# A change to a kernel

A Trainium2 kernel in Tile. Each change is traced through the code before it is run; then its result is given, and at the end why.

## The inputs

From the reference program:

~~~python
D_MODEL = 1024
BATCH = 1
SEQ = 256
DEPTH = 1
GRID_W = 64
CTX_LEN = 256
EPS = 1e-6
S5_WIDTH = D_MODEL
S5_GROUP = 16
S5_GROUPS = S5_WIDTH // S5_GROUP
S5_STATE = 64
S5_DT_MIN = 1e-3
S5_DT_MAX = 1e-1
SSD_WIDTH = 2 * D_MODEL
SSD_HEADDIM = 64
SSD_HEADS = SSD_WIDTH // SSD_HEADDIM
SSD_GROUPS = 8
SSD_HPG = SSD_HEADS // SSD_GROUPS
SSD_STATE = 128
SSD_CONV = 5
SSD_CHUNK = 128
SSD_CONV_DIM = SSD_WIDTH + 2 * SSD_GROUPS * SSD_STATE
SSD_DT_MIN = 1e-3
SSD_DT_MAX = 1e-1
IN_STATE_COLS = S5_WIDTH + SSD_CONV_DIM + 2 * SSD_HEADS
IN_COLS = IN_STATE_COLS + SSD_WIDTH + 2 * D_MODEL
IN_SPLITS = (S5_WIDTH, S5_WIDTH + SSD_CONV_DIM, IN_STATE_COLS, IN_STATE_COLS + SSD_WIDTH, IN_STATE_COLS + SSD_WIDTH + D_MODEL)
N_EXPERTS = 32
TOP_K = 4
D_EXPERT = D_MODEL
SWIGLU_ALPHA = 1.702
SWIGLU_LIMIT = 7.0
MOE_BLOCK = 128
kernel_name = 'hybrid_s5_ssd_moe_dit_block'
~~~

The reference program's inputs, by name, type and shape:

~~~text
x: float32 [1, 256, 1024]
c: float32 [1, 1024]
ctx: float32 [1, 256, 1024]
c_ctx: float32 [1024]
ada_w: float32 [1, 1024, 6144]
ada_b: float32 [1, 6144]
norm_mix_w: float32 [1, 1024]
w_in: float32 [1, 1024, 9280]
s5_lam_re: float32 [1, 2, 64, 64]
s5_lam_im: float32 [1, 2, 64, 64]
s5_log_dt: float32 [1, 2, 64]
s5_b_re: float32 [1, 2, 64, 64, 16]
s5_b_im: float32 [1, 2, 64, 64, 16]
s5_c_re: float32 [1, 2, 64, 16, 64]
s5_c_im: float32 [1, 2, 64, 16, 64]
s5_d: float32 [1, 1024]
s5_glu_w: float32 [1, 1024, 1024]
s5_glu_b: float32 [1, 1024]
ssd_conv_w: float32 [1, 5, 4096]
ssd_conv_b: float32 [1, 4096]
ssd_dt_bias: float32 [1, 2, 32]
ssd_a_log: float32 [1, 2, 32]
ssd_d: float32 [1, 32]
ssd_norm_w: float32 [1, 2048]
w_branch_a: float32 [1, 1024, 1024]
w_branch_b: float32 [1, 2048, 1024]
w_out: float32 [1, 1024, 1024]
norm_ffn_w: float32 [1, 1024]
router_w: float32 [1, 1024, 32]
router_b: float32 [1, 32]
moe_w_gate: float32 [1, 32, 1024, 1024]
moe_b_gate: float32 [1, 32, 1024]
moe_w_up: float32 [1, 32, 1024, 1024]
moe_b_up: float32 [1, 32, 1024]
moe_w_down: float32 [1, 32, 1024, 1024]
moe_b_down: float32 [1, 32, 1024]
final_norm_w: float32 [1024]
~~~

## The kernel

This version passes the check below. Parts that the changes do not touch are left out, as marked.

~~~python
import math
from contextlib import ExitStack
import concourse.bass as bass
import concourse.tile as tile
from concourse import mybir
from concourse.masks import make_identity
F32 = mybir.dt.float32
F32R = mybir.dt.float32r
BF16 = mybir.dt.bfloat16
I32 = mybir.dt.int32
U32 = mybir.dt.uint32
AF = mybir.ActivationFunctionType
ALU = mybir.AluOpType
ET = mybir.EngineType
PSUM = bass.MemoryType.PSUM
DRAM = bass.MemoryType.DRAM
P = 128
D = 1024
KD = D // P
NTOK = 256
EPS = 1e-6
NE = 32
NG = 8
CAP = 64
NBW = 11, 6
NW, NH, NL = 4, 3, 3
LOOK = 2
S5POS = 0, 1, 3, 5
PRIO = dict(gemm=-1, conv=-1, out=0, decay=0, vgen=0, states=0, wgen=0, tables=0, other=-1)
PACE = dict(out=1, decay=1, vgen=1, states=1, wgen=1, tables=1)
NEAR = 100
def bcast(ap, axis, n):
    a = ap.unsqueeze(axis)
    shape = list(a.shape)
    shape[axis] = n
    return a.to_broadcast(shape)
def build(tc, I, out, dbg=None, upto=99):
# ... lines 38 to 42 left out
    const = es.enter_context(tc.tile_pool(name="const", bufs=1))
    dram = es.enter_context(tc.tile_pool(name="dram", bufs=1, space=DRAM))
    ident = const.tile([P, P], F32, name="ident")
    make_identity(nc, ident)
    ones = const.tile([P, P], F32, name="ones")
    pool.memset(ones, 1.0)
    def tri(name, base, cm, step, t=None):
        t = const.tile([P, P], F32, name=name) if t is None else t
        pool.affine_select(out=t, in_=ones, compare_op=ALU.is_ge, fill=0.0, base=base,
                           pattern=[[step, P]], channel_multiplier=cm)
        return t
    triUL = const.tile([P, 2, P], F32, name="triUL")
# ... lines 55 to 58 left out
    epsc = const.tile([P, 1], F32, name="epsc")
    dve.memset(epsc, EPS)
    halfpi = const.tile([P, 1], F32, name="halfpi")
    dve.memset(halfpi, math.pi / 2)
    md = dram.tile([2, 4, 512], F32, name="md")
    def modrow(dst, v):
        act.dma_start(dst, md.rearrange("h j n -> (h j) n")[2 * v:2 * v + 2].rearrange("a n -> (a n)").partition_broadcast(P))
    late = ExitStack()
    L = late.enter_context(tc.tile_pool(name="late", bufs=1))
    W = late.enter_context(tc.tile_pool(name="wstream", bufs=NW))
    H = late.enter_context(tc.tile_pool(name="whi", bufs=NH))
    ps = late.enter_context(tc.tile_pool(name="ps", bufs=1, space=PSUM))
    front = ExitStack()
    F = front.enter_context(tc.tile_pool(name="front", bufs=1, side="right"))
    def mm_ps(name="mm"):
        return ps.tile([P, 512], F32, tag="mm", name=name, bufs=2)
    def aux_ps(name="aux"):
        return ps.tile([P, 512], F32, tag="aux", name=name, bufs=2)
    def s5_ps(name="s5"):
        return ps.tile([P, 512], F32, tag="s5", name=name, bufs=2)
    def y_ps(name="yps"):
        return ps.tile([P, 512], F32, tag=name, name=name, bufs=1)
    cc = F.tile([P, 2, KD], F32, name="cc")
    sp.dma_start(cc, I["ccol"])
    xall = [F.tile([P, D], F32, tag=("R", "et", "rt", "et")[t], name="xall", bufs=1 + t % 2) for t in range(4)]
    for t in range(4):
        act.dma_start(xall[t], (I["xp"], I["ctx"])[t // 2][t % 2 * P:t % 2 * P + P, :])
    s5p = F.tile([P, 3, 64], F32, tag="cv3", name="s5p", bufs=2)
    sp.dma_start(s5p, I["s5p"])
    def param(shape, src, name):
        t = F.tile(shape, F32, name=name)
        pool.dma_start(t, src)
        return t
    adab1 = param([P, 16], I["adab1"], "adab1")
    nmw = param([P, KD], I["nmw"], "nmw")
    wdt = F.tile([P, KD, 64], F32, tag="cv0", name="wdt", bufs=2)
    pool.dma_start(wdt, I["wdt"])
    arow = F.tile([P, 64], F32, tag="cv1", name="arow", bufs=2)
    pool.dma_start(arow, I["alog"].partition_broadcast(P))
    dtb = F.tile([P, 64], F32, tag="cv2", name="dtb", bufs=2)
# ... lines 99 to 105 left out
    s5b = L.tile([P, 2, 64, 16], F32, tag="l8a", name="s5b")
    pool.dma_start(s5b, I["s5b"])
    sil = F.tile([P, 2, KD], F32, name="sil")
    act.activation(sil, cc, AF.Silu)
    scl = F.tile([P, KD, 32], F32, name="scl")
    dve.tensor_copy(scl[:, :, 0:16], bcast(sil[:, 0, :], 2, 16))
    dve.tensor_copy(scl[:, :, 16:32], bcast(sil[:, 1, :], 2, 16))
    ss = F.tile([P, 4], F32, name="ss")
    for t in range(4):
        junk = F.tile([P, D], F32, tag="xw1", name="junk")
        act.activation(junk, xall[t], AF.Square, accum_out=ss[:, t:t + 1])
    rstd = F.tile([P, 4], F32, name="rstd")
    act.activation(rstd, ss, AF.Sqrt, scale=1.0 / D, bias=epsc)
# ... lines 119 to 121 left out
    xT = L.tile([P, KD, 512], F32, tag="ybT", name="xT")
# ... lines 123 to 128 left out
    def s5_discretise():
        lr, li, ld = s5p[:, 0, :], s5p[:, 1, :], s5p[:, 2, :]
        n = [0]
        both = F.tile([P, 32, 64], F32, tag="Y", name="s5small")
        E, small = both[:, 0:18].rearrange("p (a k) g -> p a k g", a=2), both[:, 18:32]
        def t():
            n[0] += 1
            return small[:, n[0] - 1, :]
# ... lines 137 to 145 left out
        act.activation(th, x, AF.Tanh, scale=0.5)
        r8 = F.tile([P, 64], F32, name="r8")
        act.activation(r8, x, AF.Exp, scale=8.0)
        MAGIC = 12582912.0
# ... lines 150 to 160 left out
        act.activation(sn, y, AF.Sin, scale=0.5)
        act.activation(ab, y, AF.Abs, scale=0.5)
        act.activation(cs, ab, AF.Sin, scale=-1.0, bias=halfpi)
        em = ex
        mask = F.tile([P, 64], I32, tag="rot", name="s5mask", bufs=2)
# ... lines 166 to 192 left out
        fri = F.tile([P, 2, 64], F32, tag="adab", name="s5f")
# ... lines 194 to 204 left out
        tw = F.tile([P, 4, 64], F32, tag="dg", name="s5tw")
        def cmul(o0, o1, a0, a1, b, nb):
            w = tw[:, :nb, :]
            ar, ai = E[:, 0, a0:a1, :], E[:, 1, a0:a1, :]
            br, bi = bcast(E[:, 0, b, :], 1, nb), bcast(E[:, 1, b, :], 1, nb)
            dve.tensor_mul(w, ai, bi)
            dve.tensor_mul(E[:, 0, o0:o1, :], ar, br)
            dve.tensor_sub(E[:, 0, o0:o1, :], E[:, 0, o0:o1, :], w)
            dve.tensor_mul(w, ai, br)
            dve.tensor_mul(E[:, 1, o0:o1, :], ar, bi)
            dve.tensor_add(E[:, 1, o0:o1, :], E[:, 1, o0:o1, :], w)
# ... lines 216 to 218 left out
        EP = L.tile([P, 2, 9, 64], F32, name="EP")
        pool.tensor_copy(EP[0:64], E[0:64])
        pool.tensor_copy(EP[64:128], E[64:128, :, ::-1, :])
        root = F.tile([P, 2, 64], F32, name="root")
# ... lines 223 to 244 left out
    s5["Bb"] = F.tile([P, 2, 66, 16], F32, name="Bb")
    pool.memset(s5["Bb"][:, :, 64:66, :], 0.0)
    def matvec(pe, dst, wt, c, k):
        for j in range(4):
            pe.matmul(dst[32 * j:32 * j + 32, c * P:(c + 1) * P], scl[:, k], wt[:, j * P:(j + 1) * P], start=(k == 0), stop=(k == KD - 1))
    def ada_tile(n):
        n %= NW + NH + NL
        if n < NW:
            return W.tile([P, 512], F32, tag="w", name="ada")
        return H.tile([P, 512], F32, tag="hl"[n >= NW + NH], name="ada", bufs=NH if n < NW + NH else NL)
    uh = [L.tile([P, 4, 512], F32R, tag=f"uh{i}", name=f"uh{i}") for i in range(2)]
    ul = [L.tile([P, 4, 512], F32R, tag=f"ul{i}", name=f"ul{i}") for i in range(2)]
    modc = F.tile([P, 2, 2, KD], F32, name="modc")
    sc1 = F.tile([P, 2, KD], F32, name="sc1")
    m1, m1t = aux_ps(), aux_ps()
    for c in range(4):
# ... lines 261 to 264 left out
        r1 = F.tile([P, P], F32, tag="us", name="r1")
# ... lines 266 to 271 left out
        for k in (2 * c, 2 * c + 1):
# ... lines 273 to 278 left out
            dve.tensor_tensor(l_, xT[:, k], h_.bitcast(F32), op=ALU.subtract)
    def mm3(out, a, b, first, last):
        pe.matmul(out, a[0], b[0], start=first, stop=False)
        pe.matmul(out, a[0], b[1], start=False, stop=False)
        pe.matmul(out, a[1], b[0], start=False, stop=last)
    def split(src, lo):
        w = W.tile([P, 512], F32, tag="w", name="w")
        sp.dma_start(w, src)
        hi = H.tile([P, 512], F32R, tag="h", name="hi")
        act.copy(hi, w)
        low = H.tile([P, 512], F32R, tag="l", name="low", bufs=NL)
        lo.tensor_tensor(low, w, hi.bitcast(F32), op=ALU.subtract)
        return hi, low
    U_dram = [dram.tile([P, 8, 64], F32, name=f"U{ct}") for ct in range(8)]
    def column(src, x, n, lo):
        pt = mm_ps()
        nk = src.shape[1]
        for k in range(nk):
            kk = k % 4
            if kk == 0:
                w = split(src[:, k:k + 4].rearrange("p k c -> p (k c)"), lo)
            mm3(pt[:, 0:n], [a[:, kk * P:(kk + 1) * P] for a in w], x(k), k == 0, k == nk - 1)
        return pt
    def ux(n):
        return lambda k: (uh[k // 4][:, k % 4, 0:n], ul[k // 4][:, k % 4, 0:n])
    id16 = F.tile([P, 16], F32, name="id16")
# ... lines 305 to 307 left out
    def ssd_dt():
        act.activation(arow, arow, AF.Exp)
        wdh = H.tile([P, KD, 64], F32R, tag="h", name="wdh")
        act.copy(wdh, wdt)
        wdl = H.tile([P, KD, 64], F32R, tag="l", name="wdl", bufs=NL)
# ... lines 313 to 316 left out
        dtr = F.tile([64, 512], F32, tag="Ut", name="dtr")
# ... lines 318 to 322 left out
        dtt = F.tile([P, 4, 4, 64], F32, tag="et", name="dtt", bufs=2)
        dtt = [dtt[:, i] for i in range(4)] + [F.tile([P, 4, 64], F32, tag="xtok", name="dtq")]
        def tt():
            n[0] += 1
            return dtt[n[0]]
# ... lines 328 to 330 left out
        act.activation(e, e, AF.Exp, scale=-1.0)
# ... lines 332 to 340 left out
        dt = F.tile([P, 4, 64], F32, tag="dg", name="dt")
        dve.scalar_tensor_tensor(dt, q, 2.0, x, op0=ALU.mult, op1=ALU.add)
        dtA = F.tile([P, 4, 64], F32, tag="Cn", name="dtA")
# ... lines 344 to 351 left out
        arows = F.tile([64, 256], F32, tag="us", name="arows")
        act.copy(arows, pr[0:64, 0:256])
        acd = dram.tile([64, 256], F32, name="acd")
        act.dma_start(acd, arows)
        lnd = F.tile([P, 2, 64], F32, name="lnd")
        act.activation(lnd, dt[:, 0:2], AF.Ln)
        acs = F.tile([P, 2, 64], F32, name="acs")
# ... lines 359 to 370 left out
        wend = F.tile([P, 8, 32], F32, name="wend")
# ... lines 372 to 375 left out
    ybT = L.tile([P, 16, 256], F32, tag="ybT", name="ybT")
    gate = {}
    def mixers():
        plan = Plan(nc)
        pe, dve, act, pool, sp = plan.pe, plan.dve, plan.act, plan.pool, plan.sp
        tile_, mark, slot = plan.tile, plan.mark, plan.slot
# ... lines 382 to 384 left out
        def add(kind, src, n, *who):
            cols.append((kind, src, n, who))
# ... lines 387 to 398 left out
        def gemm():
            blocks = [(i, k) for i, c in enumerate(cols) for k in range(0, KD, 4)]
            seq, raw, cut = blocks, {}, {}
            def load(b):
                raw[b] = tile_(W, [P, 512], F32, "w", NW)
                i, k = b
                sp.dma_start(raw[b], cols[i][1][:, k:k + 4].rearrange("p k c -> p (k c)"))
            def parts_of(b):
                w = raw.pop(b)
                yield "act", w, slot("h", NH)
                hi = tile_(H, [P, 512], F32R, "h", NH)
                act.copy(hi, w)
                lo = dve if plan.clock["dve"] + 600 < plan.clock["pool"] + 1200 else pool
                yield lo.name, hi, slot("l", NL)
                low = tile_(H, [P, 512], F32R, "l", NL)
                lo.tensor_tensor(low, w, hi.bitcast(F32), op=ALU.subtract)
                cut[b] = hi, low
            for b in seq[:NW]:
                yield "sp",
                load(b)
            for b in seq[:LOOK]:
                yield from parts_of(b)
            for n, b in enumerate(seq):
                if n + LOOK < len(seq):
                    yield from parts_of(seq[n + LOOK])
                i, k = b
                kind, src, w_, who = cols[i]
                if k == 0:
                    if i >= 2:
                        yield "pe", ("free", i - 2)
                    acc[i] = tile_(ps, [P, 512], F32, "mm", 2, True)
                pt = acc[i][:, 0:w_]
                yield "pe", cut[b][0], cut[b][1]
                w = cut.pop(b)
                for kk in range(4):
                    a = [x[:, kk * P:(kk + 1) * P] for x in w]
                    x = ux(w_)(k + kk)
                    pe.matmul(pt, a[0], x[0], start=(k + kk == 0), stop=False)
                    pe.matmul(pt, a[0], x[1], start=False, stop=False)
                    pe.matmul(pt, a[1], x[0], start=False, stop=(k + kk == KD - 1))
                if k:
                    mark(("col", i))
                plan.at("gemm", n / len(seq))
                if n + NW < len(seq):
                    yield "sp", slot("w", NW)
                    load(seq[n + NW])
        def take(*who):
            i = where[who]
            return i, acc[i], ("col", i)
# ... lines 448 to 477 left out
        def sigmoids():
            for v in range(2):
                n = 4 - 2 * v
                tags = [(F, "et")] * 2 if v == 0 else [(L, "xl")] * 2 + [(L, "mb")] * 2
                for m in range(8):
                    yield "act", ("col", where["gate", v, m]), ("out", NG - 1), AF.Sigmoid
                    if m % n == 0:
                        t_ = tile_(tags[m // n][0], [P, n, 256], F32, tags[m // n][1], 2)
                    i, pt, _ = take("gate", v, m)
                    gate[v, m] = t_[:, m % n]
                    act.activation(gate[v, m], pt[:, 0:256], AF.Sigmoid)
                    mark(("free", i))
# ... lines 490 to 502 left out
        def outer(dst, a, b, negate, name):
            shape = list(dst.shape[2:])
            t1 = tile_(F, [P] + shape, F32, name, 1)
            ee, cc_ = [bcast(x, 3, shape[2]) for x in a], [bcast(x, 2, shape[1]) for x in b]
            dve.tensor_mul(t1, ee[1], cc_[1])
            yield "dve",
            dve.tensor_mul(dst[:, 0], ee[0], cc_[0])
            yield "dve",
            dve.tensor_sub(dst[:, 0], dst[:, 0], t1)
            yield "dve",
            t2 = tile_(F, [P] + shape, F32, name, 1)
            dve.tensor_mul(t2, ee[1], cc_[0])
            yield "dve",
            dve.tensor_mul(dst[:, 1], ee[0], cc_[1])
            yield "dve",
            if negate:
                dve.scalar_tensor_tensor(dst[:, 1], dst[:, 1], -1.0, t2, op0=ALU.mult, op1=ALU.subtract)
            else:
                dve.tensor_add(dst[:, 1], dst[:, 1], t2)
        Vs, Ss = {}, {}
        ys = []
        def vgen():
            for n in range(16):
                g0 = 4 * n
                plan.at("vgen", n / 16)
                if n:
                    yield "dve", ("turned", n - 1)
                V = tile_(F, [P, 2, 4, 16, 8], F32, "V", 1)
                yield "dve",
                yield from outer(V, [Bb[:, ri, g0:g0 + 4, :] for ri in range(2)],
                                 [EP[:, ri, 7::-1, g0:g0 + 4].rearrange("p t g -> p g t") for ri in range(2)], False, "vtv")
                Vs[n] = V
                mark(("V", n))
        tabs = {}
        def tables():
            for qt in range(4):
# ... lines 539 to 541 left out
                T = tile_(F, [P, 2, 16, 34], F32, "T")
                R = tile_(F, [P, 16, 64], F32, "R")
# ... lines 544 to 566 left out
        def states():
            for qt in range(4):
                yield "dve", ("T", qt)
                T, R = tabs.pop(qt)
                Y = tile_(F, [P, 2, 16, 64], F32, "Y")
# ... lines 572 to 619 left out
                S = tile_(L, [P, 2, 16, 32], F32, "l4a")
# ... lines 621 to 633 left out
        def outputs():
            for qt in range(4):
# ... lines 636 to 645 left out
                sd = dram.tile([16, 4, 4, 240], F32, name=f"strip{qt}")
# ... lines 647 to 681 left out
                def apply(b):
                    yield "pe", ("S", qt)
                    for ri in range(2):
                        for j in range(4):
                            pe.matmul(yb[32 * j:32 * j + 32, b * P:(b + 1) * P], Ss[qt][:, ri, 4 * j + b],
                                      Wts[b][:, ri, j].rearrange("p t h -> p (t h)"),
                                      start=(b == 0 and ri == 0), stop=False, skip_group_check=True)
# ... lines 689 to 729 left out
        cv = {}
        def conv(first):
            for n in range(first, 4 * NG, 2):
                g, i = n // 4, n % 4
# ... lines 734 to 751 left out
        def gates_z():
            for g in range(NG):
                for i in range(2):
                    yield ("act", ("col", where["ssd", g, 4 + i]), AF.Silu) + ((("out", g - 2),) if g > 1 else ())
                    if i == 0:
                        zt = cv[g, 4] = tile_(F, [P, 2, 256], F32, "zt", 2)
                    c, pt, _ = take("ssd", g, 4 + i)
                    act.activation(zt[:, i, :], pt[:, 0:256], AF.Silu)
                    mark(("free", c))
                mark(("z", g))
# ... lines 762 to 783 left out
        def aux():
            return tile_(ps, [P, 512], F32, "aux", 2, True)
        def ssd():
            for g in range(NG):
                plan.at("out", g / NG)
                h4 = slice(4 * g, 4 * g + 4)
                def scale(dst, src, i):
                    dve.tensor_tensor(dst.rearrange("p a (h c) -> p a h c", h=4), src.rearrange("p a (h c) -> p a h c", h=4),
                                      bcast(wend[:, i:i + 2, h4], 3, 64), op=ALU.mult)
                def tokens(s_):
                    px = aux()
                    for c_ in range(2):
                        for i in range(2):
                            pe.transpose(px[:, c_ * 256 + i * P:c_ * 256 + (i + 1) * P], cv[g, i][:, s_, c_ * P:(c_ + 1) * P], ident)
                    return px.rearrange("p (c x) -> p c x", c=2)
# ... lines 799 to 806 left out
                BT = cv[g, 2]
# ... lines 808 to 814 left out
                CT = cv[g, 3]
# ... lines 816 to 846 left out
                for d_ in range(2):
# ... lines 848 to 853 left out
                    for m_ in range(2):
                        yield "pe", et, rt, pv
                        for i in range(2):
                            for c_ in range(2):
                                cl = slice(c_ * P, (c_ + 1) * P)
                                for hh in range(2):
# ... lines 860 to 862 left out
                                    else:
                                        lhs, rhs = pv[:, d_, (c_ if d_ == 0 else 1 - c_), 64 * h:64 * h + 64], rt[:, h, cl]
                                    pe.matmul(py[64 * hh:64 * hh + 64, i * 256 + c_ * P:i * 256 + (c_ + 1) * P], lhs, rhs,
                                              start=(d_ == 0 and m_ == 0 and i == 0 and c_ == 0), stop=(d_ == 1 and m_ == 1),
                                              skip_group_check=True)
                    mark(("used", 2 * g + d_))
                yield "dve", py
                yv = tile_(L, [P, 2, 256], F32, "mb", 2)
                for i in range(2):
                    dve.scalar_tensor_tensor(yv[:, i], cv[g, i][:, 0], ssdd[:, 2 * g + i:2 * g + i + 1], py[:, i * 256:(i + 1) * 256],
                                             op0=ALU.mult, op1=ALU.add)
                yield "dve", ("z", g)
# ... lines 875 to 884 left out
                rs = tile_(F, [P, 2], F32, "rs", 2)
                act.activation(rs, pn[:, 0:2], AF.Sqrt, scale=1.0 / 256, bias=epsc)
                yield "dve", rs
                dve.reciprocal(rs, rs)
# ... lines 889 to 898 left out
        plan.add(gemm(), "gemm")
        for first in range(2):
            plan.add(conv(first), "conv")
        plan.add(inputs(), "other")
        plan.add(modulations(), "other")
# ... lines 904 to 911 left out
        plan.run()
        return plan, ys[0]
    ssd_dt()
    for q4 in range(4):
# ... lines 916 to 921 left out
    def parts(name, tags, src):
        if len(tags) > 1:
            h_, l_ = (L.tile([P, 8, 256], F32R, tag=tags[i], name=name + "hl"[i]) for i in range(2))
        else:
            both = L.tile([P, 2, 8, 256], F32R, tag=tags[0], name=name)
            h_, l_ = both[:, 0], both[:, 1]
        for i in range(4):
            o = slice(2 * i, 2 * i + 2)
            act.copy(h_[:, o], src[:, o])
            dve.tensor_tensor(l_[:, o], src[:, o], h_[:, o].bitcast(F32), op=ALU.subtract)
        return lambda k: (h_[:, k], l_[:, k])
    yx = parts("y", ("uh0", "uh1"), yT)
    yah = L.tile([P, 8, 256], F32R, tag="ul0", name="yah")
    yal = L.tile([P, 8, 256], F32R, tag="ul1", name="yal")
    for m in range(8):
        pt = column(I["glu"][m], yx, 256, lo_late)
        sg = F.tile([P, 256], F32, tag=("us", "Ut")[m % 2], name="sg")
        act.activation(sg, pt[:, 0:256], AF.Sigmoid, bias=glub[:, m:m + 1])
        dve.tensor_mul(sg, yT[:, m], sg)
        act.copy(yah[:, m], sg)
        dve.tensor_tensor(yal[:, m], sg, yah[:, m].bitcast(F32), op=ALU.subtract)
    mT = L.tile([P, 8, 256], F32, tag="l8a", name="mT")
# ... lines 944 to 949 left out
    keep = es.enter_context(tc.tile_pool(name="keep", bufs=1, side="right", reuse_waits="tile"))
    h2 = keep.tile([P, 2, D], F32, name="h2")
    bst = [keep.tile([96, D], BF16, name=f"bst{i}") for i in range(3)]
    oneh = keep.tile([96, NE], BF16, name="oneh")
    for s_ in range(3):
        dve.tensor_copy(oneh[32 * s_:32 * s_ + 32, :], ident[32 * s_:32 * s_ + 32, 32 * s_:32 * s_ + 32])
    for i in range(3):
        bt = L.tile([96, D], F32, tag="bt", name="mbias")
# ... lines 958 to 966 left out
    BW = es.enter_context(tc.tile_pool(name="moew", bufs=NBW[0], side="right", reuse_waits="tile"))
# ... lines 968 to 975 left out
    gm = L.tile([P, D], F32, tag="l4a", name="gm")
    modrow(gm, 0)
    for h in range(4):
        wt = [split(I["wo"][h][:, 2 * i:2 * i + 2].rearrange("p k c -> p (k c)"), lo_late) for i in range(4)]
        hs = slice(256 * h, 256 * h + 256)
        xlat = L.tile([P, 2, 256], F32, tag="xl", name="xlat", bufs=2)
# ... lines 982 to 992 left out
    M = es.enter_context(tc.tile_pool(name="moe", bufs=1, reuse_waits="tile"))
    experts.more = es.enter_context(tc.tile_pool(name="moew2", bufs=NBW[1], reuse_waits="tile"))
    moe(tc, I, out, dbg, M, BW, ident, ones, triUs, epsc, modrow, h2, oneh, bst, experts)
    es.close()
LOG = None
class Plan:
    SETS = {AF.Silu: 1, AF.Exp: 2, AF.Sqrt: 3, AF.Sigmoid: 4, AF.Gelu_apprx_tanh: 5}
    def __init__(self, nc):
        self.clock = dict.fromkeys(("pe", "dve", "act", "pool", "sp", "dma"), 0.0)
        self.ready, self.used, self.slots, self.psum = {}, {}, {}, set()
        self.last, self.table, self.streams, self.writer, self.pos = 0.0, 0, [], {}, {}
        self.pe, self.dve, self.act, self.pool, self.sp = (
            Planned(self, name, eng) for name, eng in
            (("pe", nc.tensor), ("dve", nc.vector), ("act", nc.scalar), ("pool", nc.gpsimd), ("sp", nc.sync)))
    def tile(self, pool, shape, dt, tag, bufs=1, psum=False):
        t = pool.tile(shape, dt, tag=tag, name=tag, bufs=bufs)
        self.ready[t.name] = self.slot(tag, bufs)
        self.slots.setdefault(tag, []).append(t.name)
        if psum:
            self.psum.add(t.name)
        return t
    def slot(self, tag, bufs):
        of = self.slots.get(tag, [])
        return self.used.get(of[-bufs], 0.0) if len(of) >= bufs else 0.0
    def mark(self, name):
        self.ready[name] = self.last
    def add(self, stream, prio):
        self.streams.append((prio, stream))
    def when(self, step):
        eng, *needs = step
        t = self.clock[eng]
        for n in needs:
            if isinstance(n, (int, float)):
                t = max(t, n)
            elif isinstance(n, tuple):
                if n not in self.ready:
                    return None
                t = max(t, self.ready[n])
            elif isinstance(n, AF):
                t += 1300 * (self.SETS.get(n, self.table) != self.table)
            else:
                t = max(t, self.ready.get(key(n), 0.0))
        return t
    def run(self):
        live = []
        for name, gen in self.streams:
            step = next(gen, None)
            if step is not None:
                live.append([name, gen, step])
        while live:
            times = [self.when(e[2]) for e in live]
            first = min(t for t in times if t is not None)
            eng = live[times.index(first)][2][0]
            among = [e for e, t in zip(live, times) if t is not None and t <= first + NEAR and e[2][0] == eng]
            e = min(among, key=self.rank)
            e[2] = next(e[1], None)
            if e[2] is None:
                live.remove(e)
    def at(self, name, fraction):
        self.pos[name] = fraction
    def rank(self, e):
        name = e[0]
        return PRIO[name] + PACE.get(name, 0) * (self.pos.get(name, 0) - self.pos.get("gemm", 0))
def key(x):
    return getattr(x, "tensor", x).name
class Planned:
    def __init__(self, plan, name, eng):
        self.plan, self.name, self.eng = plan, name, eng
    def __getattr__(self, op):
        fn, plan, name = getattr(self.eng, op), self.plan, self.name
        def call(*args, **kw):
            aps = [a for a in (*args, *kw.values()) if hasattr(a, "shape")]
            out, ins = aps[0], aps[1:]
            n = math.prod(out.shape[1:])
            start = max([plan.clock[name]] + [plan.ready.get(key(a), 0.0) - 60 * (plan.writer.get(key(a)) == name) for a in aps])
            if op == "dma_start":
                plan.clock[name] = start + 60
                plan.clock["dma"] = max(plan.clock["dma"], start + 500) + max(math.prod(out.shape) * 4 / 360, 450)
                end = plan.clock["dma"] + 1600
            else:
                cost = self.cost(op, args, kw, out, ins, n)
                end = plan.clock[name] = start + cost
                end += 60
            for a in aps:
                plan.used[key(a)] = max(plan.used.get(key(a), 0.0), end)
            plan.ready[key(out)] = end
            plan.writer[key(out)] = name if op != "dma_start" else None
            plan.last = end
            r = fn(*args, **kw)
            if LOG is not None: LOG.append((name, start, end, op, key(out), r))
            return r
        return call
    def cost(self, op, args, kw, out, ins, n):
        plan, name = self.plan, self.name
        if name == "pe":
            wide = ins[0]
            m = math.prod(wide.shape[1:])
            part = 0.25 if m <= 32 else 0.5 if m <= 64 else 1
            if op == "transpose":
                return 109 * wide.shape[0] / P
            return max(n, 16) * (4 if ins[1].dtype == F32 else 1) * 0.42 * part
        if name == "act":
            f = next((a for a in args if isinstance(a, AF)), None)
# ... lines 1096 to 1102 left out
        if op == "reciprocal":
            return 63 + 6.3 * n
        fast = op in ("tensor_copy", "tensor_scalar") and not any(key(a) in plan.psum for a in (out, *ins))
        return 63 + (0.52 if fast else 1.05) * n
def rms_rows(nc, pl, src, epsc, name):
    T = src.shape[1]
    ss = pl.tile([P, T], F32, name=name + "ss")
    for t in range(T):
        junk = pl.tile([P, D], F32, tag="xe", name=name + "junk", bufs=2)
        nc.scalar.activation(junk, src[:, t], AF.Square, accum_out=ss[:, t:t + 1])
    nc.scalar.activation(ss, ss, AF.Sqrt, scale=1.0 / D, bias=epsc)
    nc.vector.reciprocal(ss, ss)
    return ss
class Shared:
    def __init__(self, M, pst):
        self.M, self.pst, self.got = M, pst, {}
    def sb(self, tag, cols, bufs=1, dt=F32):
        if tag not in self.got:
            self.got[tag] = self.M.tile([P, cols], dt, tag=tag, name=tag, bufs=bufs)
        return self.got[tag]
    def ps(self, key, tag, bufs):
        if key not in self.got:
            self.got[key] = self.pst(tag, bufs)
        return self.got[key]
def moe(tc, I, out, dbg, M, BW, ident, ones, triUs, epsc, modrow, h2, oneh, bst, load):
    nc = tc.nc
    dve, act, pe, pool, sp = nc.vector, nc.scalar, nc.tensor, nc.gpsimd, nc.sync
    es = ExitStack()
    ps = es.enter_context(tc.tile_pool(name="moeps", bufs=1, space=PSUM, reuse_waits="tile"))
    def pst(tag, bufs):
        return ps.tile([P, 512], F32, tag=tag, name="p_" + tag, bufs=bufs)
    nfw = M.tile([P, D], F32, tag="ye", name="nfw", bufs=1)
    act.dma_start(nfw, I["nfw"].partition_broadcast(P))
    wsc = M.tile([P, D], F32, tag="gf", name="wsc", bufs=1)
    modrow(wsc, 2)
    dve.scalar_tensor_tensor(wsc, wsc, 1.0, nfw, op0=ALU.add, op1=ALU.mult)
    shf = M.tile([P, D], F32, tag="ye", name="shf", bufs=1)
    modrow(shf, 1)
    r = rms_rows(nc, M, h2, epsc, "f")
    xf = load.more.tile([P, 2, D], F32, tag="w", name="xf")
    xh = M.tile([P, 2, D], F32R, tag="xh", name="xh")
    xl = M.tile([P, 2, D], F32R, name="xl")
# ... lines 1145 to 1148 left out
    rw = M.tile([P, KD, NE], F32, tag="oST", name="rw")
    act.dma_start(rw, I["rw"])
    rb = M.tile([P, NE], F32, name="rb")
    act.dma_start(rb, I["rb"].partition_broadcast(P))
    xfT = []
    for k in range(0, KD, 2):
        pt = pst("gu", 2)
        for kk in range(2):
            for t in range(2):
                pe.transpose(pt[:, kk * 256 + t * P:kk * 256 + (t + 1) * P], xf[:, t, (k + kk) * P:(k + kk + 1) * P], ident)
        if k % 4 == 0:
            xfT.append(M.tile([P, 4, 256], F32, tag="xe", name="xfT", bufs=2))
        act.copy(xfT[k // 4][:, k % 4:k % 4 + 2].rearrange("p k t -> p (k t)"), pt)
    plT = pst("t", 2)
    for k in range(KD):
        pe.matmul(plT[0:NE, 0:256], rw[:, k], xfT[k // 4][:, k % 4], start=(k == 0), stop=(k == KD - 1))
    lgT = M.tile([NE, 256], F32, tag="oSg", name="lgT")
    act.copy(lgT, plT[0:NE, 0:256])
    pl = pst("t", 2)
    for t in range(2):
        pe.transpose(pl[:, t * NE:(t + 1) * NE], lgT[:, t * P:(t + 1) * P], ident[0:NE, 0:NE])
    lg = M.tile([P, 2, NE], F32, name="lg")
    dve.tensor_tensor(lg, pl[:, 0:2 * NE].rearrange("p (t e) -> p t e", t=2), bcast(rb, 1, 2), op=ALU.add)
    dbg("lg", lg)
    for t in range(2):
        act.copy(xh[:, t], xf[:, t])
        pool.tensor_tensor(xl[:, t], xf[:, t], xh[:, t].bitcast(F32), op=ALU.subtract)
    iot = M.tile([P, NTOK], F32, name="iot")
    pool.iota(iot, pattern=[[1, NTOK]], base=0, channel_multiplier=0, allow_small_or_imprecise_dtypes=True)
    v8 = M.tile([P, 2, 8], F32, name="v8")
    i8 = M.tile([P, 2, 8], U32, name="i8")
    i8f = M.tile([P, 2, 8], F32, name="i8f")
    ge = M.tile([P, 2, 4], F32, name="ge")
    nm = M.tile([P, 2], F32, name="nm")
    sm = M.tile([P, 2], F32, name="sm")
    gate = M.tile([P, 2, NE], F32, name="gate")
    sel = M.tile([P, 2, NE], F32, name="sel")
# ... lines 1186 to 1190 left out
    oh = M.tile([P, 2, 4, NE], F32, tag="oxu", name="oh")
# ... lines 1192 to 1197 left out
    dve.reciprocal(sm, sm)
    pr = pst("t", 2)
    pe.matmul(pr[:, 0:NE], triUs, sel[:, 0], start=True, stop=True)
    pe.matmul(pr[:, NE:2 * NE], triUs, sel[:, 1], start=True, stop=False)
# ... lines 1202 to 1204 left out
    posm = M.tile([P, 2, NE], F32, name="posm")
# ... lines 1206 to 1208 left out
    pos3 = M.tile([P, 2, NE // 2, 3], F32, name="pos3")
# ... lines 1210 to 1218 left out
    cnt = M.tile([1, NE], I32, name="cnt")
# ... lines 1220 to 1222 left out
    gf = M.tile([P, D], F32, tag="gf", name="gf")
    modrow(gf, 3)
    wts = load.wts
    def gemm(dst, e, i, lhs, c):
        nq = P // c
        n = D // nq
        for q in range(nq):
            pe.matmul(dst[c * q:c * q + c, 0:n], oneh[:, e:e + 1].to_broadcast([96, c]), bst[i][:, n * q:n * q + n],
                      start=True, stop=False)
        for k in range(KD):
            for q in range(nq):
                w, o = wts[e, i, (k * D + n * q) // load.unit], (k * D + n * q) % load.unit
                pe.matmul(dst[c * q:c * q + c, 0:n], lhs(k), w[:, o:o + n], start=False, stop=(k == KD - 1))
    def swiglu(pg, pu, g_, s_, u_):
        dve.tensor_scalar(g_, pg, 7.0, None, op0=ALU.min)
        sg = act.activation(s_, g_, AF.Sigmoid, scale=1.702)
        dve.tensor_scalar(u_, pu, -7.0, 7.0, op0=ALU.max, op1=ALU.min)
        dve.scalar_tensor_tensor(u_, u_, 1.0, g_, op0=ALU.add, op1=ALU.mult)
        return sg, dve.tensor_mul(u_, u_, s_)
    class Pair:
        def __init__(self, e0):
            self.e0 = e0
            S = self.S = M.tile([P, 2, 3, CAP], F32R, tag="S", name="S", bufs=2)
            dve.tensor_tensor(S, bcast(bcast(iot[:, 0:CAP], 1, 3), 1, 2), bcast(pos3[:, :, e0 // 2], 3, CAP), op=ALU.is_equal)
            self.Xe = M.tile([P, KD, P], F32, tag="xe", name="xe", bufs=2)
            for k0 in range(0, KD, 4):
                pt = pst("t", 2)
                for k in range(4):
                    n = 0
                    for t in range(2):
                        for x in (xh, xl):
                            pe.matmul(pt[:, k * P:(k + 1) * P], x[:, t, (k0 + k) * P:(k0 + k + 1) * P],
                                      S[:, t, 0:2].rearrange("p j s -> p (j s)"), start=(n == 0), stop=(n == 3))
                            n += 1
                act.copy(self.Xe[:, k0:k0 + 4].rearrange("p k s -> p (k s)"), pt)
        def slots(self):
            S, e0 = self.S.bitcast(F32), self.e0
            pt = pst("t", 2)
            for o in range(2):
                for t in range(2):
                    pe.transpose(pt[:, (2 * o + t) * P:(2 * o + t + 1) * P], S[:, t, o:o + 2].rearrange("p j s -> p (j s)"), ident)
            self.ST = M.tile([P, 2, 2, P], F32, tag="ST", name="ST", bufs=1)
            act.copy(self.ST.rearrange("p o t c -> p (o t c)"), pt)
            pg = pst("t", 2)
            for o in range(2):
                for t in range(2):
                    pe.matmul(pg[:, 2 * o:2 * o + 2], S[:, t, o:o + 2].rearrange("p j s -> p (j s)"), gate[:, t, e0:e0 + 2],
                              start=(t == 0), stop=(t == 1))
            self.gs = M.tile([P, 2, 2], F32, tag="gs", name="gs", bufs=2)
            dve.tensor_copy(self.gs.rearrange("p o j -> p (o j)"), pg[:, 0:4])
            self.y = M.tile([P, 2, 512], F32, tag="ye", name="ye")
        def inner(self, j):
            e = self.e0 + j
            pg, pu = pst("gu", 2), pst("gu", 2)
            def xe(k):
                return self.Xe[:, k, j * CAP:(j + 1) * CAP]
            gemm(pg, e, 0, xe, CAP)
            gemm(pu, e, 1, xe, CAP)
            g_, s_, u_ = (M.tile([P, 512], F32, tag=n, name=n) for n in ("ag", "as", "au"))
            self.u = u_
            return swiglu(pg, pu, g_, s_, u_)
        def outer(self, j):
            e = self.e0 + j
            u_ = self.u
            pa = pst("t", 2)
            for q in range(4):
                pe.transpose(pa[:, q * P:(q + 1) * P], u_[:, q * P:(q + 1) * P], ident)
            aT = M.tile([P, 4, 2, CAP], F32, tag="aT", name="aT")
            act.copy(aT.rearrange("p a b s -> p (a b s)"), pa)
            if j == 0:
                self.slots()
            py = pst("y", 2)
            for q in range(2):
                pe.matmul(py[64 * q:64 * q + 64], oneh[:, e:e + 1].to_broadcast([96, CAP]), bst[2][:, 512 * (q ^ j):512 * (q ^ j) + 512],
                          start=True, stop=False)
            for k in range(KD):
                for q in range(2):
                    c = k * D + 512 * (q ^ j)
                    pe.matmul(py[64 * q:64 * q + 64], aT[:, k % 4, k // 4], wts[e, 2, c // load.unit][:, c % load.unit:c % load.unit + 512],
                              start=False, stop=(k == KD - 1))
            for nh in range(2):
                rows = slice(64 * (nh ^ j), 64 * (nh ^ j) + 64)
                dve.scalar_tensor_tensor(self.y[rows, nh], py[rows], self.gs[rows, nh, j:j + 1], gf[rows, 512 * nh:512 * nh + 512],
                                         op0=ALU.mult, op1=ALU.mult)
        def scatter(self, t):
            for nh in range(2):
                pc = pst("sc", 2)
                pe.matmul(pc, self.ST[:, nh, t], self.y[:, nh], start=True, stop=True)
                ya = h2[:, t, 512 * nh:512 * nh + 512]
                dve.tensor_add(ya, ya, pc)
    def extra_in(e, base, c, T):
        nq = P // c
        n = D // nq
        nb = n // P
        S = T.sb("oS", 128).rearrange("p (t s) -> p t s", t=2)[:, :, 0:c]
        Sg = T.sb("oSg", 256).rearrange("p (t q s) -> p t q s", t=2, q=nq)
        i_ = iot[:, base:base + c]
        for t in range(2):
            dve.tensor_scalar(S[:, t], i_, posm[:, t, e:e + 1], None, op0=ALU.is_equal)
        for t in range(2):
            dve.tensor_scalar(Sg[:, t], bcast(i_, 1, nq), posm[:, t, e:e + 1], gate[:, t, e:e + 1], op0=ALU.is_equal, op1=ALU.mult)
        pt = T.ps("t0", "t", 2)
        m = 0
        for t in range(2):
            for x in (xh, xl):
                for q in range(nq):
                    pe.matmul(pt[c * q:c * q + c, 0:n], S[:, t], x.bitcast(F32)[:, t, n * q:n * q + n], start=(m == 0), stop=(m == 3))
                m += 1
        xt = T.sb("oaT", 512)[:, 0:n]
        act.copy(xt, pt[:, 0:n])
        pt = T.ps("t1", "t", 2)
        for b in range(nb):
            pe.transpose(pt[:, b * P:(b + 1) * P], xt[:, b * P:(b + 1) * P], ident)
        xu = T.sb("oxu", 512)[:, 0:n]
        act.copy(xu, pt[:, 0:n])
        Xe = xu.rearrange("p (b q s) -> p b q s", b=nb, q=nq)
        pg, pu = T.ps("g", "gu", 2), T.ps("u", "gu", 2)
        gemm(pg, e, 0, lambda k: Xe[:, k % nb, k // nb], c)
        gemm(pu, e, 1, lambda k: Xe[:, k % nb, k // nb], c)
        pt = T.ps("t0", "t", 2)
        for t in range(2):
            pe.transpose(pt[:, t * P:(t + 1) * P], Sg[:, t].rearrange("p q s -> p (q s)"), ident)
        ST = T.sb("oST", 256)
        act.copy(ST, pt[:, 0:256])
        g_, s_ = (T.sb(nm_, 512)[:, 0:n] for nm_ in ("ag", "as"))
        swiglu(pg[:, 0:n], pu[:, 0:n], g_, s_, xu)
    def extra_out(e, c, T, Tp, after=()):
        nq = P // c
        n = D // nq
        nb = n // P
        ST, u_ = T.sb("oST", 256), T.sb("oxu", 512)
        pa = Tp.ps("t1", "t", 2)
        for b in range(nb):
            pe.transpose(pa[:, b * P:(b + 1) * P], u_[:, b * P:(b + 1) * P], ident)
        aT = T.sb("oaT", 512)[:, 0:n]
        first = [act.copy(aT, pa[:, 0:n])]
        aT = aT.rearrange("p (b q s) -> p b q s", b=nb, q=nq)
        py = Tp.ps("t0", "t", 2)
        gemm(py, e, 2, lambda k: aT[:, k % nb, k // nb], c)
        ys = u_[:, 0:n]
        for q in range(nq):
            o = slice(c * q, c * q + c)
            first.append(dve.tensor_mul(ys[o], py[o, 0:n], gf[o, n * q:n * q + n]))
        for a, b in zip(first, after):
            tc.add_manual_dep(a.ins, b.ins.name, mybir.DependencyInfo(mybir.DependencyClass.NoSync, mybir.DependencyReason.DATA), reason="order")
        per = 512 // n
        banks = [Tp.ps(*b, 2) for b in (("sc0", "sc"), ("sc1", "sc"), ("t1", "t"), ("t0", "t"))]
        for t0 in range(0, 2, per):
            for t in range(t0, t0 + per):
                for q in range(nq):
                    o = slice(c * q, c * q + c)
                    pe.matmul(banks[t0 * nq + q][:, (t - t0) * n:(t - t0 + 1) * n], ST[o, t * P:(t + 1) * P], ys[o], start=True, stop=True)
            for q in range(nq):
                ya = h2[:, t0:t0 + per, n * q:n * q + n]
                dve.tensor_add(ya, ya, banks[t0 * nq + q].rearrange("p (t n) -> p t n", t=per))
    engs = [ET.PE, ET.Activation, ET.DVE]
    def overflow(e, n, rest, T):
        if not rest:
            return
        base, c = rest[0]
        with tc.If(n > base):
            overflow(e, n, rest[1:], T)
            extra_in(e, base, c, T)
            if base > CAP:
                extra_out(e, c, T, T)
    pair = Pair(0)
    last = None
    for e in range(NE):
        load.until(e + 1, sum(NBW))
        n = nc.values_load(cnt[0:1, e:e + 1], engines=engs, min_val=0, max_val=NTOK)
        T = Shared(M, pst)
        overflow(e, n, [(CAP, 32), (96, 32), (128, 64), (192, 64)], T)
        after = pair.inner(e % 2)
        this = pair
        if e % 2 == 0 and last:
            for t in range(2):
                last.scatter(t)
        if e % 2 and e + 1 < NE:
            last, pair = pair, Pair(e + 1)
        with tc.If(n > CAP):
            extra_out(e, 32, T, Shared(M, pst), after)
        this.outer(e % 2)
    ss = M.tile([P, 2], F32, name="oss")
    act.activation(ss, epsc.to_broadcast([P, 2]), AF.Sqrt)
    fnw = M.tile([P, D], F32, tag="xe", name="fnw", bufs=2)
    act.dma_start(fnw, I["fnw"].partition_broadcast(P))
    for t in range(2):
        pair.scatter(t)
        junk = M.tile([P, D], F32, tag="xe", name="junk", bufs=2)
        act.activation(junk, h2[:, t], AF.Square, accum_out=ss[:, t:t + 1])
        act.activation(ss[:, t:t + 1], ss[:, t:t + 1], AF.Sqrt, scale=1.0 / D, bias=epsc)
        dve.reciprocal(ss[:, t:t + 1], ss[:, t:t + 1])
        dve.scalar_tensor_tensor(h2[:, t], h2[:, t], ss[:, t:t + 1], fnw, op0=ALU.mult, op1=ALU.mult)
        sp.dma_start(out[t * P:(t + 1) * P, :], h2[:, t])
    es.close()
class Loads:
    def __init__(self, nc, I, BW, unit):
        self.nc, self.I, self.BW, self.unit = nc, I, BW, unit
        self.wts, self.n = {}, 0
        self.per = KD * D // unit
        self.order = [(e, i, u) for e in range(NE) for i in range(3) for u in range(self.per)]
    def until(self, e, ahead):
        while self.n < min(3 * self.per * (e - 1) + ahead, len(self.order)):
            e_, i, u = self.order[self.n]
            self.n += 1
            pool = self.BW if (self.n - 1) % sum(NBW) < NBW[0] else self.more
            w = pool.tile([P, self.unit], F32, tag="w", name="mw")
            src = self.I[("mg", "mu", "md")[i]][e_].rearrange("p k n -> p (k n)")
            self.nc.sync.dma_start(w, src[:, u * self.unit:(u + 1) * self.unit])
            self.wts[e_, i, u] = w
def layout(inp):
    import numpy as np
    def c(a):
        return np.ascontiguousarray(a)
    A = {}
# ... lines 1438 to 1450 left out
    def tiles(cols):
        return wi[:, :, cols].reshape(KD, P, -1, P).transpose(2, 1, 0, 3)
# ... lines 1453 to 1462 left out
    def q(a):
        return a.transpose(0, 2, 1).reshape(P, 64)
# ... lines 1465 to 1476 left out
    def wtile(w, nk, cols):
        return c(w.reshape(nk, P, -1, cols).transpose(2, 1, 0, 3))
# ... lines 1479 to 1491 left out
def kernel(**inputs):
# ... lines 1493 to 1497 left out
    I = {k[3:]: nc.dram_tensor(k, v.shape, mybir.dt.from_np(v.dtype), kind="ExternalInput").ap()
         for k, v in arrays.items()}
    out = nc.dram_tensor("out", (NTOK, D), F32, kind="ExternalOutput").ap()
    with tile.TileContext(nc) as tc:
        build(tc, I, out)
    r = run_bass_kernel_spmd(nc, [arrays], core_ids=[0])
# ... lines 1504 to 1506 left out
~~~

## The check

Each version is built for the chip and then run in the instruction-level simulator with its race detector on. The run must end, and the outputs must be finite and agree with the reference within bounds. A version can fail by a data race, a semaphore race, a deadlock, NaN or inf, wrong values, a read of memory that it has not written, or a refusal by the build. The simulator fills memory that was never written with NaN and refuses most reads of bytes that still belong to an earlier tile. Tile gives a tile its slot at its first write; tiles of one tag take their slots in the order in which the code first writes them, while other ready work may be reordered; a deadlock over slots is found when the kernel is built. The race detector takes semaphore waits and drains, with what follows from them, as order. Queue order serves between TensorE's matmuls and transposes, except in the row-tile case below; on another engine it does not order a compute instruction's write after an earlier compute instruction's read, whatever the distance. It also counts as data races, when nothing orders them, two engines on one PSUM bank and 32-partition quadrant, reads included; two matmuls from different row tiles of one tiling mode into one bank and quadrant; and two Pool instructions in which different Q7 cores both read or both write the same 16 partitions, the cores being counted from each operand's start partition. A wait on an engine's compute instruction covers its earlier compute instructions. Most reads of SBUF or PSUM bytes last written under another tensor's name are refused, padding included.

## Change 1, to the kernel above

~~~diff
--- before.py
+++ after.py
@@ -1300,9 +1300,11 @@
                     c = k * D + 512 * (q ^ j)
                     pe.matmul(py[64 * q:64 * q + 64], aT[:, k % 4, k // 4], wts[e, 2, c // load.unit][:, c % load.unit:c % load.unit + 512],
                               start=False, stop=(k == KD - 1))
+            self.py = py
+        def scale(self, j):
             for nh in range(2):
                 rows = slice(64 * (nh ^ j), 64 * (nh ^ j) + 64)
-                dve.scalar_tensor_tensor(self.y[rows, nh], py[rows], self.gs[rows, nh, j:j + 1], gf[rows, 512 * nh:512 * nh + 512],
+                dve.scalar_tensor_tensor(self.y[rows, nh], self.py[rows], self.gs[rows, nh, j:j + 1], gf[rows, 512 * nh:512 * nh + 512],
                                          op0=ALU.mult, op1=ALU.mult)
         def scatter(self, t):
             for nh in range(2):
@@ -1346,7 +1348,7 @@
         act.copy(ST, pt[:, 0:256])
         g_, s_ = (T.sb(nm_, 512)[:, 0:n] for nm_ in ("ag", "as"))
         swiglu(pg[:, 0:n], pu[:, 0:n], g_, s_, xu)
-    def extra_out(e, c, T, Tp, after=()):
+    def extra_out(e, c, T, Tp):
         nq = P // c
         n = D // nq
         nb = n // P
@@ -1355,16 +1357,14 @@
         for b in range(nb):
             pe.transpose(pa[:, b * P:(b + 1) * P], u_[:, b * P:(b + 1) * P], ident)
         aT = T.sb("oaT", 512)[:, 0:n]
-        first = [act.copy(aT, pa[:, 0:n])]
+        act.copy(aT, pa[:, 0:n])
         aT = aT.rearrange("p (b q s) -> p b q s", b=nb, q=nq)
         py = Tp.ps("t0", "t", 2)
         gemm(py, e, 2, lambda k: aT[:, k % nb, k // nb], c)
         ys = u_[:, 0:n]
         for q in range(nq):
             o = slice(c * q, c * q + c)
-            first.append(dve.tensor_mul(ys[o], py[o, 0:n], gf[o, n * q:n * q + n]))
-        for a, b in zip(first, after):
-            tc.add_manual_dep(a.ins, b.ins.name, mybir.DependencyInfo(mybir.DependencyClass.NoSync, mybir.DependencyReason.DATA), reason="order")
+            dve.tensor_mul(ys[o], py[o, 0:n], gf[o, n * q:n * q + n])
         per = 512 // n
         banks = [Tp.ps(*b, 2) for b in (("sc0", "sc"), ("sc1", "sc"), ("t1", "t"), ("t0", "t"))]
         for t0 in range(0, 2, per):
@@ -1376,32 +1376,35 @@
                 ya = h2[:, t0:t0 + per, n * q:n * q + n]
                 dve.tensor_add(ya, ya, banks[t0 * nq + q].rearrange("p (t n) -> p t n", t=per))
     engs = [ET.PE, ET.Activation, ET.DVE]
-    def overflow(e, n, rest, T):
-        if not rest:
-            return
-        base, c = rest[0]
-        with tc.If(n > base):
-            overflow(e, n, rest[1:], T)
-            extra_in(e, base, c, T)
-            if base > CAP:
+    levels = (CAP, 32), (96, 32), (128, 64), (192, 64)
+    def deeper(e, n, rest, T):
+        if rest:
+            base, c = rest[0]
+            with tc.If(n > base):
+                extra_in(e, base, c, T)
                 extra_out(e, c, T, T)
+                deeper(e, n, rest[1:], T)
     pair = Pair(0)
     last = None
     for e in range(NE):
+        this = pair
         load.until(e + 1, sum(NBW))
         n = nc.values_load(cnt[0:1, e:e + 1], engines=engs, min_val=0, max_val=NTOK)
         T = Shared(M, pst)
-        overflow(e, n, [(CAP, 32), (96, 32), (128, 64), (192, 64)], T)
-        after = pair.inner(e % 2)
-        this = pair
+        this.inner(e % 2)
         if e % 2 == 0 and last:
             for t in range(2):
                 last.scatter(t)
         if e % 2 and e + 1 < NE:
             last, pair = pair, Pair(e + 1)
         with tc.If(n > CAP):
-            extra_out(e, 32, T, Shared(M, pst), after)
+            extra_in(e, *levels[0], T)
         this.outer(e % 2)
+        with tc.If(n > CAP):
+            Tp = Shared(M, pst)
+            extra_out(e, 32, T, Tp)
+            deeper(e, n, levels[1:], T)
+        this.scale(e % 2)
     ss = M.tile([P, 2], F32, name="oss")
     act.activation(ss, epsc.to_broadcast([P, 2]), AF.Sqrt)
     fnw = M.tile([P, D], F32, tag="xe", name="fnw", bufs=2)
~~~

### Trace

1. The hunks in diff order.
 - `outer` now ends with `self.py = py`. A new `scale(j)` does the two DVE `scalar_tensor_tensor` calls into `self.y` from `self.py` (tag `y`, 2 banks), `self.gs` and `gf`.
 - `extra_out` loses `after`, its list `first` and the `add_manual_dep` loop.
 - `overflow` becomes `deeper`: in each level `extra_in`, `extra_out`, then the next level, all on one `T`.
 - The expert loop: `inner` comes first. `extra_in(e, *levels[0], T)` sits in an `If` before `outer`. A second `If` after `outer` does `extra_out(e, 32, T, Tp)` and `deeper(e, n, levels[1:], T)`, and `scale` closes the trip. Among the tags touched: PSUM `gu`, `t`, `y`, `sc`; SBUF `oS`, `oSg`, `oaT`, `oxu`, `oST`, `ag`, `as`.

2. Does `scale` read what `outer` wrote, under the same names? `self.py` is the tile that `py = pst("y", 2)` gave in the same trip. `self.gs` is written in `slots`, called from `outer(0)`, so it exists for `scale(0)` and `scale(1)`. The rows for j=0 are 0-63 with nh=0 and 64-127 with nh=1; for j=1 they swap, so the four half-tiles of `self.y` are all written before `last.scatter` two trips later. One `y` tile is written per expert and read in that same trip, so two slots suffice. `this = pair` now stands before `pair` is rebound, so at e=1 `this` is still Pair(0). This hunk closes.

3. Does losing `after` lose a needed ordering? The edges were `NoSync`, pointing from `extra_out`'s copy and multiplies to the two `swiglu` instructions of `inner`. They only fixed an issue order; data dependencies come from the tile accesses themselves. The unused return value of `inner` is harmless. Nothing waits on them.

4. Arguments: `levels` is a tuple of four pairs, `levels[0]` is (64, 32), and `extra_in(e, *levels[0], T)` fills `base`, `c`. `levels[1:]` starts at (96, 32), and `rest[0]` unpacks. With `c`=32: nq=4, n=256, nb=2; with 64: nq=2, n=512, nb=4. In `extra_out`, `banks[t0 * nq + q]`: for n=256, per=2, t0=0, q=0..3, four banks; for n=512, per=1, index up to 1*2+1=3. In range.

5. The PSUM slots. The tags `gu`, `t`, `y`, `sc` have 2 banks each, 8 in all, which is every bank the Trainium skill's PSUM page gives a partition. No bank is left for a further slot.

6. Trip e=0, tag `t`, in the order of the code. The router and Pair(0) take and give back slots first: each of those tiles is evacuated by a copy and not named again. `inner` uses only `gu`. Then, in the first `If`, `extra_in` calls `T.ps("t0", "t", 2)`, whose matmuls take one slot, and `T.ps("t1", "t", 2)`, whose transposes take the other. The third call, `T.ps("t0", "t", 2)` for the `Sg` transposes, returns the tile kept in `got`. Both `t` slots now belong to T.t0 and T.t1.

7. When are T.t0 and T.t1 free again? A tile is released after all its accessors. `Shared.ps` keeps a tile as long as the object lives: `if key not in self.got`. The second `If` runs `deeper(e, n, levels[1:], T)`, with the same `T`. Its `extra_in(e, 96, 32, T)` again asks `T.ps("t0", "t", 2)` and gets the very tile of step 6, then T.t1 likewise. `extra_out(e, c, T, T)` uses both once more, and levels 128 and 192 repeat it. So the last accessor of T.t0 and T.t1 is in the innermost `If` after `outer`. That these levels may not run for a given count does not matter: they are traced by Python for every e.

8. What asks for tag `t` between? First `outer(0)`: `pa = pst("t", 2)`, written by four `pe.transpose` calls. Then `slots()`, with `pt` and `pg`, both `pst("t", 2)`. Then in the second `If`, `Tp = Shared(M, pst)` is a fresh object, so `Tp.ps("t1", "t", 2)` and `Tp.ps("t0", "t", 2)` are new tiles. All five are first written before `deeper` touches T.t0. With two slots, both held, `pa` has nowhere to go.

9. Could the scheduler get out of this by running the second `If` ahead of `outer`? First writes of one tag keep the code's order, so Tp.t1 cannot take a slot before `pa` has had one. Even without that, the second `If` is one discrete unit, and inside it `extra_out` needs slots for Tp.t1 and Tp.t0 before `deeper`'s accesses to T.t0 and T.t1, for which their release waits. `extra_out` comes first in that block and precedes `deeper` on the shared SBUF tiles too: `T.sb("oxu", 512)` is read by the first and overwritten by the second. The cycle is: `pa` waits for T.t0 or T.t1 to be released; the release waits for `deeper`; `deeper` waits for `extra_out`; `extra_out` waits for a `t` slot behind `pa`.

10. How did the earlier version avoid it? There the nested levels ran first, all within `overflow`, and `extra_in` for base 64 closed T's use of `t0` and `t1` before `outer`. The later `extra_out` used a new `Shared` for PSUM, and no access to T's PSUM tiles followed. The new code keeps the fresh `Tp`, yet returns to `T` afterwards.

11. Remaining tags. `gu`: T's `g` and `u` are first written in the first `If`, after `inner`'s pair is read by `swiglu`, and are used last in `deeper`; the next `gu` request is `inner` of the next expert. No cycle. `sc`: `Tp.sc0` and `Tp.sc1` finish in `extra_out`, then T's own are created in `deeper`. `y`: not used by the extras. SBUF `ag`, `as`, `oxu`, `oST`, `oaT`, `oS`, `oSg`: no other first write of these tags lies between T's first and last use; `outer` uses `aT`, a different tag from `oaT`. Only `t` is caught.

12. Weighing. The slot cycle on tag `t` is met at e=0, on every schedule, and at build time, before any data moves. `self.py`, the indices and the dropped edges closed. The forecast is a deadlock over slots reported when the kernel is built: `pa` of `outer(0)` wants a bank while T.t0 and T.t1 hold both until `deeper`. The remaining doubt is whether the builder would release a tile differently from the all-accessors rule.

Verdict before the run: it deadlocks (chance of passing: 4 in 100).

### Result

The version deadlocked.

~~~text
DeadlockException: Deadlock detected!
Tile mw_9634 (needed by I-9635, InstDMACopy from kernel.py::1434) is waiting for a slot of tag 'w' of pool 'moew' (bufs=11); all of that tag's slots are held by mw_8800, mw_8802, mw_8804, mw_8806, mw_8808, mw_8810, mw_8812, mw_8814, mw_8816, mw_8818, mw_8820.
Tile p_y_10545 (needed by I-10546, InstMatmult from kernel.py::1296) is waiting for a slot of tag 'y' of pool 'moeps' (bufs=2); all of that tag's slots are held by p_y_9199, p_y_9878.
Tile mw_9656 (needed by I-9657, InstDMACopy from kernel.py::1434) is waiting for a slot of tag 'w' of pool 'moew2' (bufs=6); all of that tag's slots are held by mw_8991, mw_8993, mw_8995, mw_8997, mw_8999, mw_9001.
Tile S_11062 (needed by I-11063, InstTensorTensor from kernel.py::1246) is waiting for a slot of tag 'S' (without tag= or offset=, a tile's tag is its name) of pool 'moe' (bufs=2); all of that tag's slots are held by S_8952, S_9716.
Tile p_t_9177 (needed by I-9178, InstMatmult from kernel.py::1289) is waiting for a slot of tag 't' of pool 'moeps' (bufs=2); all of that tag's slots are held by p_t_9068, p_t_9087.
Tile p_gu_9670 (needed by I-9672, InstMatmult from kernel.py::1230) is waiting for a slot of tag 'gu' of pool 'moeps' (bufs=2); all of that tag's slots are held by p_gu_9092, p_gu_9093.
If the tiles on a line above must be live at the same time, raise bufs= for their tag or give some of them another tag.
  line 1504, in kernel: with tile.TileContext(nc) as tc:
~~~

## Trying a fix

Steps 6 to 9 found this fault: `p_t_9177`, needed at line 1289, is `pa`, and its holders `p_t_9068` and `p_t_9087` are the kept `t0` and `t1` of `T`. One repair is to end their use before `outer`; handing `deeper` the object `Tp` does so.

~~~diff
--- before.py
+++ after.py
@@ -1404,5 +1404,5 @@
             Tp = Shared(M, pst)
             extra_out(e, 32, T, Tp)
-            deeper(e, n, levels[1:], T)
+            deeper(e, n, levels[1:], Tp)
         this.scale(e % 2)
     ss = M.tile([P, 2], F32, name="oss")
~~~

`T.t0` and `T.t1` now end in the first `If`, so `pa`, `pt`, `pg` and then `Tp.t1`, `Tp.t0` can follow in two slots. `Tp` also makes new SBUF tiles in `deeper`; each reuses its single slot after `extra_out` has finished with `T`, so space is unchanged. The `gu` tiles of `T` end after the first `swiglu`. The remaining risk is tiles last used in nested `If` blocks, or a race behind the deadlock; a pass is likely. Chance of passing: 85 in 100.

The patched version deadlocked.

~~~text
DeadlockException: Deadlock detected!
Tile oaT_9301 (needed by I-9278, BassTileConditionalBlock from kernel.py::1383) is waiting for a slot of tag 'oaT' (without tag= or offset=, a tile's tag is its name) of pool 'moe' (bufs=1); all of that tag's slots are held by oaT_9085.
If the tiles on a line above must be live at the same time, raise bufs= for their tag or give some of them another tag.
  line 1504, in kernel: with tile.TileContext(nc) as tc:
~~~

### A second try, on top of the first

The first fault is gone: no tile of tag `t` is named. The patch fell short by handing `deeper` SBUF tiles from `Tp` as well. Line 1383 is the `If` of `deeper`; the block I-9278 there needs `oaT_9301`, a new `Tp` tile. The one slot is held by `oaT_9085`, which `T` wrote in the first `If` and `extra_out` reads in the second. Likely a tile brought into a block from outside keeps its slot until that block ends, so the nested block waits for its own parent. `oxu` and `oST` are carried in the same way. A repair must keep the SBUF tiles of `T` throughout and take only PSUM tiles from `Tp`. Splitting the two arguments of `extra_in`, as `extra_out` already does, needs no extra slot.

~~~diff
--- before.py
+++ after.py
@@ -1313,5 +1313,5 @@
                 ya = h2[:, t, 512 * nh:512 * nh + 512]
                 dve.tensor_add(ya, ya, pc)
-    def extra_in(e, base, c, T):
+    def extra_in(e, base, c, T, Tp):
         nq = P // c
         n = D // nq
@@ -1324,5 +1324,5 @@
         for t in range(2):
             dve.tensor_scalar(Sg[:, t], bcast(i_, 1, nq), posm[:, t, e:e + 1], gate[:, t, e:e + 1], op0=ALU.is_equal, op1=ALU.mult)
-        pt = T.ps("t0", "t", 2)
+        pt = Tp.ps("t0", "t", 2)
         m = 0
         for t in range(2):
@@ -1333,5 +1333,5 @@
         xt = T.sb("oaT", 512)[:, 0:n]
         act.copy(xt, pt[:, 0:n])
-        pt = T.ps("t1", "t", 2)
+        pt = Tp.ps("t1", "t", 2)
         for b in range(nb):
             pe.transpose(pt[:, b * P:(b + 1) * P], xt[:, b * P:(b + 1) * P], ident)
@@ -1339,8 +1339,8 @@
         act.copy(xu, pt[:, 0:n])
         Xe = xu.rearrange("p (b q s) -> p b q s", b=nb, q=nq)
-        pg, pu = T.ps("g", "gu", 2), T.ps("u", "gu", 2)
+        pg, pu = Tp.ps("g", "gu", 2), Tp.ps("u", "gu", 2)
         gemm(pg, e, 0, lambda k: Xe[:, k % nb, k // nb], c)
         gemm(pu, e, 1, lambda k: Xe[:, k % nb, k // nb], c)
-        pt = T.ps("t0", "t", 2)
+        pt = Tp.ps("t0", "t", 2)
         for t in range(2):
             pe.transpose(pt[:, t * P:(t + 1) * P], Sg[:, t].rearrange("p q s -> p (q s)"), ident)
@@ -1378,11 +1378,11 @@
     engs = [ET.PE, ET.Activation, ET.DVE]
     levels = (CAP, 32), (96, 32), (128, 64), (192, 64)
-    def deeper(e, n, rest, T):
+    def deeper(e, n, rest, T, Tp):
         if rest:
             base, c = rest[0]
             with tc.If(n > base):
-                extra_in(e, base, c, T)
-                extra_out(e, c, T, T)
-                deeper(e, n, rest[1:], T)
+                extra_in(e, base, c, T, Tp)
+                extra_out(e, c, T, Tp)
+                deeper(e, n, rest[1:], T, Tp)
     pair = Pair(0)
     last = None
@@ -1399,10 +1399,10 @@
             last, pair = pair, Pair(e + 1)
         with tc.If(n > CAP):
-            extra_in(e, *levels[0], T)
+            extra_in(e, *levels[0], T, T)
         this.outer(e % 2)
         with tc.If(n > CAP):
             Tp = Shared(M, pst)
             extra_out(e, 32, T, Tp)
-            deeper(e, n, levels[1:], Tp)
+            deeper(e, n, levels[1:], T, Tp)
         this.scale(e % 2)
     ss = M.tile([P, 2], F32, name="oss")
~~~

No SBUF tile of the extras is now replaced inside a block: `T` serves all levels, and its single slots are next asked for by a later expert. `Tp` gets its `t` and `sc` tiles in the second `If` and keeps them. Its two `gu` tiles are new, but those of `T` end with the first `If`. `scale` still holds one `y` slot of two. The risk left is a slot rule for nested blocks or a race hidden so far; a pass is likely. Chance of passing: 85 in 100.

The patched version passed the check.

The pass confirms the split: PSUM tiles from `Tp`, SBUF tiles from `T`. The patch cures the deadlock for the check; the patched version was not run on a chip. Nothing of the change is given up. No run tested the `gu` hunk alone. Try 1's "each reuses its single slot" is false for `oaT`. Try 2's "must keep the SBUF tiles" is too strong: two slots for `oaT`, `oxu` and `oST` are another way to try, if space allows.

## Why change 1 failed

The deciding rule is Tile's: a slot returns only after every accessor of its tile, and tiles of one tag take slots in code order. Before the change, no access to a PSUM tile of `T` followed `outer`, so that rule was met.

The second fault has a rule too, which the runs suggest and no printed line states. A tile brought into an `If` from outside likely holds its slot until that block ends, even when its last access comes earlier in it. A nested `If` that needs a new tile of the same single-slot tag then waits for its own parent. If so, the nested block can go on with the tile already held, as in the patch that passed. Giving the tag another slot, or placing the inner `If` after the block that holds the tile, would also avoid that wait, but neither was run.

PSUM tiles of tag `t` differ. Those of `T` end in the first `If`, and those of `Tp` begin in the second and are kept there.

On a chip. The build stops while the instructions are being ordered, so no program exists and nothing reaches a chip.

The trace in hindsight. The forecast was right. Steps 7 and 8 decided it: T's tiles live into `deeper`, and `pa` asks between.

Step 3 is false in "copy and multiplies": `swiglu` returns two instructions, so `zip(first, after)` made two edges, the copy's and one multiply's.

Step 6 is false in "each of those tiles is evacuated by a copy": `pl` is read out by `dve.tensor_tensor(lg, ...)`, and the reads of the router's `pr` are left out. Neither changes the slot count.

The run of the first patch bears out the all-accessors rule that step 12 doubted: the wait on tag `t` was gone once `deeper` no longer named T's PSUM tiles. It also showed a limit that the trace had not needed, on SBUF tiles carried into a block. The patched version respects both.

To carry over. When a phase is moved between two uses of an object that caches tiles, list the tag's first writes in code order between the cached tile's first and last access, and compare them with `bufs`. Before replacing a cached tile inside an `If`, check whether the old one was brought into that block or an enclosing one from outside, and whether the tag has a spare slot.
